# A change to a kernel

A Trainium2 kernel in Tile. Each change is traced through the code before it is run; then its result is given, and at the end why.

## The inputs

From the reference program:

~~~python
D_MODEL = 1024
BATCH = 1
SEQ = 1024
DEPTH = 1
DEC_BATCH = 1
DEC_SEQ = 64
PAST_LEN = 128
CHUNK = 64
Q_BLOCK = 128
A_HEADS = 4
A_HEAD_DIM = 128
A_WIDTH = A_HEADS * A_HEAD_DIM
B_HEADS = 4
B_HEAD_DIM = 64
B_WIDTH = B_HEADS * B_HEAD_DIM
C_GROUPS = 4
C_GROUP_DIM = 64
C_WIDTH = C_GROUPS * C_GROUP_DIM
POOL_WINDOWS = (2, 4, 8, 16)
POOL_STATE = 15
D_MIX = A_WIDTH + B_WIDTH + C_WIDTH
SPLIT_SIZES = (A_WIDTH, A_WIDTH, A_WIDTH, A_WIDTH, B_WIDTH, B_WIDTH, B_WIDTH, B_WIDTH, C_WIDTH, C_WIDTH)
D_IN = 4 * A_WIDTH + 4 * B_WIDTH + 2 * C_WIDTH
N_MEM = 256
X_HEADS = 4
X_HEAD_DIM = D_MODEL // X_HEADS
EPS = 1e-6
kernel_name = 'hybrid_stream_encoder_step'
F32 = jnp.float32
_drawn_inputs = setup_inputs
def setup_inputs(seed: int = 0) -> dict:
    key = jax.random.key(seed)
    ks = jax.random.split(key, 24)
    def nrm(k, shape, scale=1.0):
        return jax.random.normal(k, shape, F32) * scale
    def gain(k, shape, s=0.05):
        return 1.0 + s * jax.random.normal(k, shape, F32)
    return {
        'x_prompt': nrm(ks[0], (BATCH, SEQ, D_MODEL)),
        'x_sample': nrm(ks[1], (DEC_BATCH, DEC_SEQ, D_MODEL)),
        'mem_prompt': nrm(ks[2], (BATCH, N_MEM, D_MODEL)),
        'cache_sb_k': nrm(ks[3], (DEPTH, DEC_BATCH, PAST_LEN, B_HEADS, B_HEAD_DIM)),
        'cache_sb_v': nrm(ks[4], (DEPTH, DEC_BATCH, PAST_LEN, B_HEADS, B_HEAD_DIM)),
        'state_hgrn': nrm(ks[5], (DEPTH, DEC_BATCH, A_HEADS, A_HEAD_DIM, A_HEAD_DIM), 0.3),
        'state_pool': nrm(ks[6], (DEPTH, DEC_BATCH, POOL_STATE, C_WIDTH)),
        'cache_mem_k': nrm(ks[7], (DEPTH, DEC_BATCH, N_MEM, X_HEADS, X_HEAD_DIM)),
        'cache_mem_v': nrm(ks[8], (DEPTH, DEC_BATCH, N_MEM, X_HEADS, X_HEAD_DIM)),
        'norm_mix_pre': gain(ks[9], (DEPTH, D_MODEL)),
        'norm_mix_post': gain(ks[10], (DEPTH, D_MODEL)),
        'w_in': nrm(ks[11], (DEPTH, D_MODEL, D_IN), D_MODEL ** -0.5),
        'hgrn_lb_logits': nrm(ks[12], (DEPTH, A_WIDTH), 0.5),
        'hgrn_onorm_g': gain(ks[13], (DEPTH, A_WIDTH)),
        'w_pool': nrm(ks[14], (DEPTH, C_GROUPS, C_GROUP_DIM, C_GROUP_DIM), C_GROUP_DIM ** -0.5),
        'pool_scale': gain(ks[15], (DEPTH, C_WIDTH), 0.1),
        'w_out': nrm(ks[16], (DEPTH, D_MIX, D_MODEL), D_MIX ** -0.5),
        'norm_x_pre': gain(ks[17], (DEPTH, D_MODEL)),
        'norm_x_post': gain(ks[18], (DEPTH, D_MODEL)),
        'norm_mem': gain(ks[19], (DEPTH, D_MODEL)),
        'w_xq': nrm(ks[20], (DEPTH, D_MODEL, D_MODEL), D_MODEL ** -0.5),
        'w_xk': nrm(ks[21], (DEPTH, D_MODEL, D_MODEL), D_MODEL ** -0.5),
        'w_xv': nrm(ks[22], (DEPTH, D_MODEL, D_MODEL), D_MODEL ** -0.5),
        'w_xo': nrm(ks[23], (DEPTH, D_MODEL, D_MODEL), D_MODEL ** -0.5),
    }
def setup_inputs(seed=0):
    import zlib
    import numpy as np
    out = dict(_drawn_inputs(seed))
    spreads = {}
    factors = {'cache_sb_k': 3.301, 'state_hgrn': 7.858}
    for name, (base, spread) in spreads.items():
        noise = np.random.default_rng([zlib.crc32(name.encode()), seed]).standard_normal(out[name].shape)
        drawn = base * np.exp(spread * noise) if base else spread * noise
        out[name] = __import__('jax').numpy.asarray(drawn.astype(out[name].dtype))
    for name, factor in factors.items():
        out[name] = (out[name] * factor).astype(out[name].dtype)
    return out
~~~

## The kernel

This version passes the check below. Parts that the changes do not touch are left out, as marked.

~~~python
from contextlib import ExitStack
import concourse.bass as bass
import concourse.tile as tile
from concourse import mybir
from concourse.masks import make_identity
from concourse._compat import with_exitstack
F32 = mybir.dt.float32
F32R = mybir.dt.float32r
BF16 = mybir.dt.bfloat16
AF = mybir.ActivationFunctionType
ALU = mybir.AluOpType
AX = mybir.AxisListType
P = 128
D = 1024
KT = D // P
SEQ = 1024
SMP = 64
T = SEQ + SMP
NT = 9
NMEM = 256
EPS = 1e-6
QSCALE = 128 ** -0.5
NEG = -1e30
PIECES = ((0, 3), (3, 6), (6, 8))
CHUNKS = ((0, 384), (384, 384), (768, 320))
URGENT = 1500
TABLE = {AF.Exp: 0, AF.Sigmoid: 2, AF.Ln: 5, AF.Silu: 18}
LEVELS = (64, 32, 16, 8, 4, 2)
FINE = (16, 8, 4, 2)
KEYS = SEQ + P + SMP
XT = 5
WARM = 14
COL = dict(aq=0, af=512, ai=1024, ag=1536, bq=2048, bk=2304, bv=2560, bg=2816, cu=3072, cg=3328)
def _rows(i):
    return P if i < 8 else SMP
class Sched:
    class Task:
        def __init__(self, gen, name, slack=0.0):
            self.gen, self.name, self.dep, self.wait = gen, name, {}, None
            self.slack = slack
    def __init__(self):
        self.t = dict(PE=0.0, ACT=0.0, DVE=0.0, POOL=0.0)
        self.tasks, self.cur, self.done = [], None, {}
    def op(self, eng, cost):
        d = self.cur.dep if self.cur is not None else {}
        start = max([self.t[eng]] + [v for e, v in d.items() if e != eng])
        self.t[eng] = start + cost
        d[eng] = start + cost
        return d[eng]
    def fresh(self, **dep):
        self.cur.dep = dict(dep)
    def spawn(self, gen, name, slack=0.0):
        t = Sched.Task(gen, name, slack)
        t.dep = dict(self.cur.dep) if self.cur is not None else {}
        self.tasks.insert(len(self.tasks) - 1 if self.tasks else 0, t)
    def ready(self, t):
        if t.wait is not None:
            if t.wait not in self.done:
                return None
            return max([self.done[t.wait]] + [v for e, v in t.dep.items() if e != "PE"]) + t.slack
        return max([0.0] + [v for e, v in t.dep.items() if e != "PE"]) + t.slack
    def run(self, main):
        self.tasks.append(Sched.Task(main, "main"))
        while self.tasks:
            best, when = None, None
            for t in self.tasks:
                r = self.ready(t)
                if r is None:
                    continue
                if r <= self.t["PE"]:
                    best = t
                    break
# ... lines 73 to 75 left out
            if best.wait is not None:
                best.dep["EV"] = self.done[best.wait]
                best.wait = None
            self.cur = best
            try:
                best.wait = next(best.gen)
            except StopIteration:
                self.done[best.name] = max([0.0] + list(best.dep.values()))
                self.tasks.remove(best)
            self.cur = None
@with_exitstack
def hybrid_step(
    ctx: ExitStack,
    tc: tile.TileContext,
    x_prompt, x_sample, mem_prompt, cache_sb_k, cache_sb_v, state_hgrn, state_pool,
# ... lines 91 to 94 left out
):
    nc = tc.nc
    PE, ACT, DVE, POOL, SP = nc.tensor, nc.scalar, nc.vector, nc.gpsimd, nc.sync
    xp, xs = x_prompt[0], x_sample[0]
    def xrows(i):
        return xp[i * P:(i + 1) * P, :] if i < 8 else xs[:, :]
    def yrows(i):
        return y_prompt[0, i * P:(i + 1) * P, :] if i < 8 else y_sample[0]
    class TP:
        def __init__(self, name, side):
            self.cm = tc.tile_pool(name=name, bufs=1, side=side, reuse_waits="tile")
            self.p = self.cm.__enter__()
        def __call__(self, shape, dt, tag, bufs=1):
            return self.p.tile(shape, dt, tag=tag, name=tag, bufs=bufs)
        def close(self):
            self.cm.__exit__(None, None, None)
    const = TP("const", "left")
    keep = TP("keep", "left")
    wpool = TP("wpool", "right")
    ps = ctx.enter_context(tc.tile_pool(name="ps", bufs=1, space=bass.MemoryType.PSUM))
    dram = ctx.enter_context(tc.tile_pool(name="scratch", bufs=1, space=bass.MemoryType.DRAM))
    x1d = dram.tile([T, D], F32, name="x1d")
    mkd = dram.tile([D, NMEM], F32, name="mkd")
    mvd = dram.tile([NMEM, D], F32, name="mvd")
    sch = Sched()
    cur = {}
    def ps_mm():
        return ps.tile([P, 512], F32, tag="mm", name="mm", bufs=3)
    def ps_tp():
        return ps.tile([P, 512], F32, tag="tp", name="tp", bufs=2)
    def ps_hg():
        return ps.tile([P, 512], F32, tag="hg", name="hg", bufs=3)
    def free(ap):
        n = 1
        for d in ap.shape[1:]:
            n *= d
        return n
    def mm(out, lhsT, rhs, start, stop, cost=None):
        n, m = free(rhs), free(lhsT)
        if cost is None:
            if lhsT.dtype == F32:
                cost = 0.04 if m <= 32 and n <= 32 else max(0.125 if m <= 64 else 0.22, n / 600.0)
            else:
                cost = max(0.113 if m > 64 else 0.06, n / 2400.0 + 0.005)
        sch.op("PE", cost)
        PE.matmul(out, lhsT=lhsT, rhs=rhs, start=start, stop=stop, skip_group_check=True)
    def tr(out, in_, n):
        sch.op("PE", 0.11)
        PE.transpose(out, in_, ident[:n, :n])
    def act(out, in_, func, **kw):
        t = TABLE.get(func)
        sw = 1.3 if t is not None and t != cur.get("table") else 0.0
        if t is not None:
            cur["table"] = t
        sch.op("ACT", 0.2 + sw + free(in_) / 1200.0)
        ACT.activation(out, in_, func, **kw)
    def tt(out, a, b, op):
        sch.op("DVE", 0.07 + free(out) / 960.0)
        DVE.tensor_tensor(out=out, in0=a, in1=b, op=op)
    def stt(out, a, s, b, op0, op1):
        sch.op("DVE", 0.07 + free(out) / 960.0)
        DVE.scalar_tensor_tensor(out=out, in0=a, scalar=s, in1=b, op0=op0, op1=op1)
    def tsc(out, a, s, op):
        sch.op("DVE", 0.07 + free(out) / 1920.0)
        DVE.tensor_scalar(out=out, in0=a, scalar1=s, scalar2=None, op0=op)
    def copy(out, a):
        sch.op("DVE", 0.07 + free(out) / 960.0)
        DVE.tensor_copy(out, a)
    def sub(out, a, b):
        tt(out, a, b, ALU.subtract)
    def urgent():
        return tc.high_priority(offset=URGENT)
    with tc.high_priority(offset=10 * URGENT):
        ones = const([P, P], F32, "ones")
        DVE.memset(ones, 1.0)
        ident = const([P, P], F32, "ident")
        make_identity(nc, ident)
        mhalf = const([P, 4], F32, "mhalf")
        POOL.memset(mhalf, -0.5)
    def late_constants():
        identb = const([P, P], BF16, "identb")
        DVE.tensor_copy(identb, ident)
        negmask = const([P, P], BF16, "negmask")
        DVE.memset(negmask, 0.0)
        POOL.affine_select(out=negmask, in_=negmask, pattern=[[-1, P]], compare_op=ALU.is_gt,
                           fill=NEG, base=0, channel_multiplier=1)
        cur["masks"] = (identb, negmask)
        reset = const([P, 512], F32, "reset")
        DVE.memset(reset, 1.0)
        DVE.memset(reset.rearrange("p (c t) -> p c t", t=P)[:, :, 0:1], 0.0)
        blkmask = const([P, 4], F32, "blkmask")
        DVE.memset(blkmask, 0.0)
        for i in range(4):
            DVE.memset(blkmask[32 * i:32 * i + 32, i:i + 1], 1.0)
        fmask = const([P, 6, 32], F32, "fmask")
        DVE.memset(fmask, 0.0)
        for li, b in enumerate(FINE + (1,)):
            v = fmask[0:32, li, :].rearrange("p (n two b) -> p n two b", two=2, b=b)[:, :, 1, :]
            nb = 32 // (2 * b)
            DVE.memset(v, 1.0)
            POOL.affine_select(out=v, in_=v, pattern=[[-2 * b, nb], [0, b]], compare_op=ALU.is_ge,
                               fill=0.0, base=0, channel_multiplier=1)
            POOL.affine_select(out=v, in_=v, pattern=[[2 * b, nb], [0, b]], compare_op=ALU.is_ge,
                               fill=0.0, base=b - 1, channel_multiplier=-1)
        POOL.affine_select(out=fmask[0:32, 5, :], in_=fmask[0:32, 5, :], pattern=[[-1, 32]],
                           compare_op=ALU.not_equal, fill=QSCALE, base=0, channel_multiplier=1)
        for i in range(1, 4):
            POOL.dma_start(fmask[32 * i:32 * i + 32], fmask[0:32])
        invw = const([P, 2], F32, "invw")
        invcnt = const([P, 2, 16], F32, "invcnt")
        for ct in range(2):
            POOL.iota(invcnt[:, ct, :], pattern=[[1, 16]], base=1, channel_multiplier=0,
                      allow_small_or_imprecise_dtypes=True)
            for g in range(2):
                w = float(2 << (2 * ct + g))
                rs = slice(64 * g, 64 * g + 64)
                DVE.memset(invw[rs, ct:ct + 1], 1.0 / w)
                DVE.tensor_scalar(out=invcnt[rs, ct, :], in0=invcnt[rs, ct, :], scalar1=w, scalar2=None, op0=ALU.min)
        DVE.reciprocal(invcnt, invcnt)
        wpl = const([P, 2, P], F32, "wpl")
        DVE.memset(wpl, 0.0)
        for g in range(4):
            rs = slice(64 * (g % 2), 64 * (g % 2) + 64)
            POOL.dma_start(wpl[rs, g // 2, rs], w_pool[0, g])
        onorm = const([P, 4], F32, "onorm")
        POOL.dma_start(onorm, hgrn_onorm_g)
        pscale = const([P, 2], F32, "pscale")
        POOL.dma_start(pscale, pool_scale)
        cur["hgrn"] = (reset, fmask, blkmask, onorm)
        cur["pool"] = (invw, invcnt, wpl, pscale)
    C = keep([P, NT, KT, P], F32, "C")
    def load_gain(pool, src, tag="gain", bufs=1):
        t = pool([P, D], F32, tag, bufs)
        SP.dma_start(t, src[0:1, :].broadcast_to([P, D]))
        return t
    def wload(src):
        raw = wpool([P, KT, P], F32, "wraw", 2)
        SP.dma_start(raw, src)
        return raw
    def split(src, hi, lo):
        act(hi, src, AF.Copy)
        sub(lo, src, hi.bitcast(F32))
    def wblock(src, offset=None, parts=1):
        save, sch.cur = sch.cur, Sched.Task(None, "w")
        with tc.high_priority(offset=URGENT if offset is None else offset):
            raw = wpool([P, KT, P], F32, "wraw", 2)
            hi = wpool([P, KT, P], F32R, "whi", 2)
            lo = wpool([P, KT, P], F32R, "wlo", 2)
            n = KT // parts
            for i in range(parts):
                SP.dma_start(raw[:, i * n:i * n + n], src[:, i * n:i * n + n])
            for i in range(parts):
                split(raw[:, i * n:i * n + n], hi[:, i * n:i * n + n], lo[:, i * n:i * n + n])
        dep, sch.cur = sch.cur.dep, save
        return hi, lo, dict(dep)
    def small():
        return const([P, 8], F32, "small", 8)
    def warm(n):
        t, wz = ps_mm(), ones.bitcast(BF16)
        for _ in range(n):
            sch.op("PE", 0.2)
            PE.matmul(t[:, :256], lhsT=wz[:, :P], rhs=wz, start=True, stop=True, skip_group_check=True)
    def rstd_of(ms, n, w=1, more=None):
        r = small()
        sch.op("POOL", 0.6)
        if more is None:
            POOL.tensor_scalar(out=r[:n, :w], in0=ms, scalar1=EPS, scalar2=None, op0=ALU.add)
        else:
            POOL.tensor_scalar(out=r[:n, :w], in0=ms, scalar1=more, scalar2=EPS, op0=ALU.add, op1=ALU.add)
        POOL.tensor_tensor(out=r[:n, :w], in0=r[:n, :w], in1=mhalf[:n, :w], op=ALU.pow)
        return r
    def norm_rows(src, n, gain, hn, junk=None):
        ms = small()
        act((hn if junk is None else junk)[:n], src, AF.Square, scale=D ** -0.5, accum_out=ms[:n, 0:1])
        r = rstd_of(ms[:n, 0:1], n)
        stt(hn[:n], src, r[:n, 0:1], gain[:n], ALU.mult, ALU.mult)
    def transpose_split(hn, n, half, dhi, dlo, c0):
        pt = ps_tp().rearrange("p (k t) -> p k t", t=P)
        for k in range(4):
            kk = half * 4 + k
            tr(pt[:, k, :n], hn[:n, kk * P:(kk + 1) * P], n)
        ks = slice(half * 4, half * 4 + 4)
        split(pt[:, :, :n], dhi[:, ks, c0:c0 + n], dlo[:, ks, c0:c0 + n])
    def mm3(out, ops, every=0):
        n, cnt = len(ops), 0
        for i, (ahi, alo, bhi, blo) in enumerate(ops):
            mm(out, ahi, bhi, i == 0, False)
            mm(out, ahi, blo, False, False)
            mm(out, alo, bhi, False, i == n - 1)
            cnt += 3
            if every and cnt >= every and i < n - 1:
                cnt = 0
                yield None
    def run(gen):
        for _ in gen:
            pass
    def c_parts(t0, n):
        full = n // P
        out = [(t0 // P, 0, full, P)]
        if n % P:
            out.append((t0 // P + full, full * P, 1, n % P))
        return out
    def hgrn(h, st, hp, hgc):
        yield f"v{h}"
        logf, lnk, q, V = st["logf"], st["lnk"], st["q"], st["V"]
        reset, fmask, blkmask, onorm = hgc
        groups = [(0, 512, P, 0), (512, 512, P, 4), (SEQ, SMP, SMP, 8)]
        S0 = hp([P, P], F32, "S0", 1)
        SP.dma_start(S0, state_hgrn[0, 0, h])
        ctxs = {}
        def prep(gi):
# ... lines 306 to 308 left out
            def g(tag, bufs=1):
                return hp([P, 512], F32, tag, bufs)[:, :width]
            G = g("G", 2)
            sch.op("DVE", 0.07 + width / 480.0)
            DVE.tensor_tensor_scan(G, reset[:, :width], lf, 0.0, ALU.mult, ALU.add)
            M = g("M")
            sub(M, lk, G)
            Gc = G.rearrange("p (c t) -> p c t", t=csz)
            E = {}
            for b in LEVELS:
# ... lines 319 to 322 left out
                ev, gv, mv, qv = [x.rearrange("p (n two b) -> p n two b", two=2, b=b) for x in (e, G, M, qq)]
                ref = gv[:, :, 0, b - 1:b].broadcast_to([P, nb, b])
                tt(ev[:, :, 0, :], mv[:, :, 0, :], ref, ALU.add)
                tt(ev[:, :, 1, :], gv[:, :, 1, :], ref, ALU.subtract)
                act(e, e, AF.Exp)
                stt(ev[:, :, 1, :], ev[:, :, 1, :], QSCALE, qv[:, :, 1, :], ALU.mult, ALU.mult)
                E[b] = e
            k = g("k")
# ... lines 331 to 346 left out
        def pause(us):
            sch.cur.dep["EV"] = sch.t["PE"] + us
            yield None
        def pe1(gi):
# ... lines 351 to 354 left out
            AT = hp([P, 4, P], F32, "AT", 1)
# ... lines 356 to 397 left out
        def pe2a(gi, S):
# ... lines 399 to 405 left out
            for c in range(nch):
# ... lines 407 to 411 left out
                S = Sn
# ... lines 413 to 432 left out
        def pe3(gi):
            t0, width, csz, v0 = groups[gi]
            nch = width // csz
            o_sb = ctxs[gi]["o"]
            pT = ps_tp().rearrange("p (c t) -> p c t", t=P)
            for c in range(nch):
                tr(pT[:, c, :csz], o_sb[:csz, c, :], csz)
            i0 = t0 // P
            cs = C[:, i0:i0 + nch, h, :csz]
            stt(cs, pT[:, :nch, :csz], onorm[:, h:h + 1], cs, ALU.mult, ALU.mult)
# ... lines 443 to 468 left out
    def sb_all(ops, pool):
# ... lines 470 to 509 left out
        def weights_T(u):
# ... lines 511 to 513 left out
            for e in range(2):
                s = u["s"][e]
                pt = ps_tp()
                wT = pool([P, 4, P], F32, "wT", 4)
                for c in range(npc):
                    w = min(P, n - c * P)
                    tr(pt[:w, c * P:c * P + nq], s[:nq, c * P:c * P + w], nq)
                ptv = pt.rearrange("p (c t) -> p c t", t=P)
                if i < 8:
                    act(wT[:, :npc, :], ptv[:, :npc, :], AF.Copy)
                else:
                    act(wT[:, 0, :nq], ptv[:, 0, :nq], AF.Copy)
                    act(wT[:SMP, 1, :nq], ptv[:SMP, 1, :nq], AF.Copy)
                u["wT"].append(wT)
        def values(u):
            (qh, ql), (kh, kl), vb, cv = ops[u["pair"]]
            i, n, nq = u["i"], u["n"], _rows(u["i"])
            npc = (n + P - 1) // P
            po = ps_hg() if u["first"] else u["before"]["po"]
            u["po"] = po
            for c in range(npc):
                for e in range(2):
                    own = slice(64 * e, 64 * e + 64)
                    first, last = u["first"] and c == 0, u["last"] and c == npc - 1
                    if i < 8:
                        mm(po[own, :nq], vb[:, u["s0"] // P + c, own], u["wT"][e][:, c, :], first, last, 0.147)
                    elif c == 0:
                        mm(po[own, :nq], cv[:, own], u["wT"][e][:, 0, :nq], first, last, 0.1)
                    else:
                        mm(po[own, :nq], vb[:SMP, 8, own], u["wT"][e][:SMP, 1, :nq], first, last, 0.1)
            if u["last"]:
                cs = C[:, i, 4 + u["pair"], :nq]
                tt(cs, po[:, :nq], cs, ALU.mult)
                sch.done[("sb", u["pair"], i)] = sch.t["DVE"]
        nu = len(units)
        for k in range(nu + 2):
            if k < nu:
                if units[k]["pair"] == 1 and units[k - 1]["pair"] == 0:
                    yield "bv1"
                ready = dict(sch.cur.dep)
                scores(units[k])
            if 0 <= k - 2 < nu:
# ... lines 556 to 558 left out
            yield None
    def proj(wb, c, hT, every=6):
        t0, n = CHUNKS[c]
        o = ps_mm()
        hhi, hlo = hT[c]
        yield from mm3(o[:, :n], [(wb[0][:, k], wb[1][:, k], hhi[:, k, :n], hlo[:, k, :n]) for k in range(KT)], every)
        cur["o"] = o
    def gate_out(o, k, t0, n):
        for (i0, off, cnt, w) in c_parts(t0, n):
            act(C[:, i0:i0 + cnt, k, :w], o[:, off:off + cnt * w].rearrange("p (i t) -> p i t", t=w), AF.Silu)
    def token_major(src, dst):
        for i0 in range(0, NT, 4):
            pt = ps_tp().rearrange("p (c t) -> p c t", t=P)
            cn = min(NT, i0 + 4) - i0
            n = _rows(i0)
            for i in range(i0, i0 + cn):
                tr(pt[:n, i - i0, :], src[:, i * P:i * P + n], P)
            act(dst[:n, i0:i0 + cn, :], pt[:n, :cn, :], AF.Copy)
    def main():
        big = TP("hT", "left")
        hT = [(big([P, KT, n], F32R, f"hhi{c}"), big([P, KT, n], F32R, f"hlo{c}")) for c, (_, n) in enumerate(CHUNKS)]
        pool = TP("start", "right")
        names = [("mk", i) for i in range(KT)] + [("cu", 0), ("cu", 1)] + [("mv", i) for i in range(KT)]
        for h in range(4):
            names += [("af", h), ("aq", h), ("ai", h), ("ag", h)]
        names += [("cg", 0), ("cg", 1), ("bg", 0), ("bg", 1)]
        names += [("bq", 0), ("bk", 0), ("bv", 0), ("bq", 1), ("bk", 1), ("bv", 1)]
        wq = {}
        def prefetch(i):
            if i < len(names):
                kind, j = names[i]
                src = w_xk[j] if kind == "mk" else w_xv[j] if kind == "mv" else w_in[COL[kind] // P + j]
                wq[i] = wblock(src, 0 if i < 2 else None, 2 if i == 0 else 1)
        xts = {}
        tiles = [("mem", i) for i in range(2)] + [("x", i) for i in range(NT)]
        def load_tile(ti):
            if ti < len(tiles):
                kind, i = tiles[ti]
                xts[ti] = pool([P, D], F32, "xt", XT)
                n = P if kind == "mem" else _rows(i)
                SP.dma_start(xts[ti][:n], mem_prompt[0, i * P:(i + 1) * P, :] if kind == "mem" else xrows(i))
        def prep_all():
            sch.fresh()
            gT = pool([P, KT], F32, "gT")
            with urgent():
                pg = ps_hg()
                for k in range(KT):
                    mm(pg[:, k:k + 1], gmrow[:, k * P:(k + 1) * P], ones[0:1, 0:1], True, True)
                copy(gT, pg[:, :KT])
                for i in range(2):
                    warm(3 if i else 0)
                    for half in range(2):
                        pt = ps_tp().rearrange("p (k t) -> p k t", t=P)
                        for k in range(4):
                            kk = half * 4 + k
                            tr(pt[:, k], xts[i][:, kk * P:(kk + 1) * P], P)
                        ks, ts_ = slice(half * 4, half * 4 + 4), slice(i * P, (i + 1) * P)
                        if i == 0:
                            for k in range(4):
                                kk = half * 4 + k
                                act(mhi[:, kk, ts_], pt[:, k], AF.Copy, scale=gT[:, kk:kk + 1])
                                stt(mlo[:, kk, ts_], pt[:, k], gT[:, kk:kk + 1], mhi[:, kk, ts_].bitcast(F32),
                                    ALU.mult, ALU.subtract)
                        else:
                            xg = pool([P, 4, P], F32, "xg", 1)
                            tt(xg, pt, gT[:, ks].unsqueeze(2).broadcast_to([P, 4, P]), ALU.mult)
                            split(xg, mhi[:, ks, ts_], mlo[:, ks, ts_])
                warm(4)
            sch.done["mem"] = max(sch.cur.dep.values())
            yield None
            with urgent():
                pr = ps_tp()
                for i in range(2):
                    ms = small()
                    act(pool([P, D], BF16, "junk", 2), xts[i], AF.Square, scale=D ** -0.5, accum_out=ms[:, 0:1])
                    load_tile(i + XT)
                    r = rstd_of(ms[:, 0:1], P)
                    dg = pool([P, P], F32, "dg", 2)
                    tsc(dg, ident, r[:, 0:1], ALU.mult)
                    mm(pr[:, i * P:(i + 1) * P], ones, dg, True, True)
                act(rbm, pr[:, :NMEM], AF.Copy)
            sch.done["rbm"] = max(sch.cur.dep.values())
            for hf in range(2):
                cs = slice(hf * 512, hf * 512 + 512)
                pg = ps_hg()
                mm(pg, ones[32:33, :], g1row[:, cs], True, True)
                act(g1[:, cs], pg, AF.Copy)
            yield None
            for ti, (kind, i) in list(enumerate(tiles))[2:]:
                sch.fresh()
                n = _rows(i)
                x = xts[ti]
                norm_rows(x[:n], n, g1, x, pool([P, D], BF16, "junk", 2))
                yield None
                for half in range(2):
                    transpose_split(x, n, half, *hT[i // 3], (i % 3) * P)
                load_tile(ti + XT)
                if i == i // 3 * 3 + 2:
                    sch.done[("x", i // 3)] = max(sch.cur.dep.values())
                yield None
        mhi = pool([P, KT, NMEM], F32R, "mhi")
        mlo = pool([P, KT, NMEM], F32R, "mlo")
        rbm = pool([P, NMEM], F32, "rbm")
        g1 = pool([P, D], F32, "g1")
        rows = pool([33, D], F32, "rows")
        gmrow, g1row = rows[0:1], rows[32:33]
        with tc.high_priority(offset=10 * URGENT):
            ACT.dma_start(gmrow, norm_mem)
            ACT.dma_start(g1row, norm_mix_pre)
        load_tile(0)
        load_tile(1)
        prefetch(0)
        load_tile(2)
        prefetch(1)
        for i in range(3, XT):
            load_tile(i)
        warm(WARM)
        sch.spawn(prep_all(), "prep")
        pad = 16
        so = pad + SEQ + pad
        tot = so + SMP
        us = []
        def pooled(j, u):
            invw, invcnt, wpl, pscale = cur["pool"]
            for (c0, dst) in ((pad + SEQ - 15, p_pool), (so + SMP - 15, s_pool)):
                SP.dma_start(dst[j * P:(j + 1) * P, :], u[:, c0:c0 + 15])
            s1 = pool([P, tot], F32, "s1", 1)
            s2 = pool([P, tot], F32, "s2", 1)
            lo = 1
            tt(s1[:, lo:], u[:, lo:], u[:, lo - 1:tot - 1], ALU.add)
            a, b = s1, s2
            shift = 2
            nlev = 2 * j + 1
            for lev in range(nlev):
                lo += shift
                if lev == nlev - 1:
                    tt(b[64:P, lo:], a[64:P, lo:], a[64:P, lo - shift:tot - shift], ALU.add)
                    copy(b[0:64, lo:], a[0:64, lo:])
                else:
                    tt(b[:, lo:], a[:, lo:], a[:, lo - shift:tot - shift], ALU.add)
                a, b = b, a
                shift *= 2
            stt(b[:, 0:SEQ], a[:, pad:pad + SEQ], invw[:, j:j + 1], u[:, pad:pad + SEQ], ALU.mult, ALU.subtract)
            tt(b[:, 0:16], a[:, pad:pad + 16], invcnt[:, j, :], ALU.mult)
            sub(b[:, 0:16], b[:, 0:16], u[:, pad:pad + 16])
            stt(b[:, SEQ:T], a[:, so:so + SMP], invw[:, j:j + 1], u[:, so:so + SMP], ALU.mult, ALU.subtract)
            yield None
            for (t0, n) in CHUNKS:
                y = ps_hg()
                mm(y[:, :n], wpl[:, j, :], b[:, t0:t0 + n], True, True)
                for (i0, off, cnt, w) in c_parts(t0, n):
                    tsc(C[:, i0:i0 + cnt, 6 + j, :w],
                        y[:, off:off + cnt * w].rearrange("p (i t) -> p i t", t=w), pscale[:, j:j + 1], ALU.mult)
        def pool_all():
            yield from pooled(0, us[0])
            yield from pooled(1, us[1])
        st, sbops = {}, {}
        for bi, (kind, j) in enumerate(names):
            if (kind, j) == ("cu", 0):
                wbs = [wq.pop(bi), wq.pop(bi + 1)]
                for c, (t0, n) in enumerate(CHUNKS):
                    n1 = min(n, SEQ - t0)
                    for j in range(2):
                        sch.fresh(**wbs[j][2])
                        yield ("x", c)
                        yield from proj(wbs[j], c, hT)
                        with urgent():
                            copy(us[j][:, pad + t0:pad + t0 + n1], cur["o"][:, :n1])
                            if n1 < n:
                                copy(us[j][:, so:so + SMP], cur["o"][:, n1:n])
                    if c == 1:
                        prefetch(bi + 2)
                        prefetch(bi + 3)
                sch.spawn(pool_all(), "pool1")
            if kind == "cu":
                continue
            wb = wq.pop(bi)
            prefetch(bi + 2)
            if bi == 2:
                late_constants()
                for j2 in range(2):
                    u = pool([P, tot], F32, "u", 2)
                    DVE.memset(u[:, 0:pad], 0.0)
                    DVE.memset(u[:, pad + SEQ:pad + SEQ + 1], 0.0)
                    POOL.dma_start(u[:, so - 15:so], state_pool[j2 * P:(j2 + 1) * P, :])
                    us.append(u)
            sch.fresh(**wb[2])
            yield None
            if kind in ("mk", "mv"):
                if kind == "mv" and j >= 2:
                    yield f"mv{j - 2}"
                if (kind, j) == ("mk", 0):
                    yield "mem"
                o = ps_mm()
                yield from mm3(o[:, :NMEM], [(wb[0][:, k], wb[1][:, k], mhi[:, k, :], mlo[:, k, :])
                                             for k in range(KT)], 6)
                rs = slice(j * P, (j + 1) * P)
                raw = pool([P, NMEM], F32, "mraw", 2)
                yield "rbm"
                with urgent():
                    tt(raw, o[:, :NMEM], rbm, ALU.mult)
                if kind == "mk":
                    SP.dma_start(p_mem_k[rs, :], raw)
                    SP.dma_start(mkd[rs, :], raw)
                else:
                    def mv_out(raw, rs):
                        yield None
                        pt = ps_tp().rearrange("p (c t) -> p c t", t=P)
                        for mt in range(2):
                            tr(pt[:, mt, :], raw[:, mt * P:(mt + 1) * P], P)
                        tm = pool([P, 2, P], F32, "mtm", 2)
                        act(tm, pt[:, 0:2, :], AF.Copy)
                        SP.dma_start(p_mem_v[0, 0].rearrange("(i p) h d -> p i (h d)", p=P)[:, :, rs], tm)
                        SP.dma_start(mvd[:, rs].rearrange("(i p) c -> p i c", p=P), tm)
                    sch.spawn(mv_out(raw, rs), f"mv{j}")
                if (kind, j) == ("mv", KT - 1):
                    yield "prep"
                    yield "pool1"
# ... lines 777 to 780 left out
            if kind == "af":
                if j >= 2:
                    yield f"hgrn{j - 2}"
                L = pool([P, T], F32, "L", 2)
# ... lines 785 to 787 left out
            elif kind == "ai":
# ... lines 789 to 791 left out
                V = pool([P, NT, P], F32, "V", 1)
# ... lines 793 to 795 left out
            elif kind == "bk":
                kh = pool([P, KEYS], F32R, "kh", 2)
                kl = pool([P, KEYS], F32R, "kl", 2)
                ck = pool([P, P], F32, "ck", 1)
                SP.dma_start(ck, cache_sb_k[j * P:(j + 1) * P, :])
                split(ck, kh[:, SEQ:SEQ + P], kl[:, SEQ:SEQ + P])
                kr = pool([P, T], F32, "kr", 1)
            elif kind == "bv":
# ... lines 804 to 807 left out
            for c, (t0, n) in enumerate(CHUNKS):
                sch.fresh(**wb[2])
                yield ("x", c)
                sch.fresh(**wb[2])
                yield from proj(wb, c, hT)
                o = cur["o"]
                n1 = min(n, SEQ - t0)
                with urgent():
                    if kind == "af":
                        act(L[:, t0:t0 + n], o[:, :n], AF.Abs)
# ... lines 818 to 849 left out
                def v_tm(vT, V, j):
                    yield None
                    if j >= 1:
                        yield f"hgrn{j - 1}"
                    token_major(vT, V)
# ... lines 855 to 873 left out
                def bv_tm(vr, vb, j, ops):
                    yield None
                    token_major(vr, vb)
                    cs = slice(j * P, (j + 1) * P)
                    SP.dma_start(p_sb_v[0, 0].rearrange("(i p) h d -> p i (h d)", p=P)[:, :, cs], vb[:, 0:8, :])
                    SP.dma_start(s_sb_v[0, 0].rearrange("p h d -> p (h d)")[:, cs], vb[0:SMP, 8, :])
# ... lines 880 to 882 left out
                    def sb_task(pool):
                        yield "bv0"
                        yield from sb_all(sbops, pool)
                    sch.spawn(sb_task(pool), "sb")
        big.close()
        big = TP("wout", "left")
        def load_wide(src, tiles, blocks):
            save, sch.cur = sch.cur, Sched.Task(None, "w")
            hi, lo = tiles
            for i, cb in enumerate(blocks):
                with urgent():
                    raw = wload(src[cb])
                    cs = slice(i * P, (i + 1) * P)
                    act(hi[:, :, cs], raw, AF.Copy)
                    sub(lo[:, :, cs], raw, hi[:, :, cs].bitcast(F32))
            dep, sch.cur = dict(sch.cur.dep), save
            return dep
# ... lines 900 to 912 left out
            def prep_h2(hT):
                for i in range(NT):
                    n = _rows(i)
                    sch.fresh()
                    yield ("x1", i)
                    hn = wpool([P, D], F32, "wraw", 2)
                    norm_rows(C[:n, i].rearrange("p k t -> p (k t)"), n, g3, hn)
                    yield None
                    for half in range(2):
                        transpose_split(hn, n, half, hT[i // 3][0], hT[i // 3][1], (i % 3) * P)
                    if i % 3 == 2:
                        sch.done[("h2", i // 3)] = max(sch.cur.dep.values())
            sch.spawn(prep_h2(h2["hT"]), "h2", 2.0)
        def side(i, res):
            n = _rows(i)
            with urgent():
                ahi = wpool([P, KT, P], F32R, "whi", 2)
                alo = wpool([P, KT, P], F32R, "wlo", 2) if n == P else ahi[:, :, n:]
                split(C[:, i, :, :n], ahi[:, :, :n], alo)
                SP.dma_start(C[:n, i].rearrange("p k t -> p (k t)"), res)
            return ahi, alo, dict(sch.cur.dep)
# ... lines 934 to 996 left out
        def softmax_rows(sc, n):
            mx = small()
            sch.op("DVE", 0.07 + 256 / 960.0)
            DVE.tensor_reduce(out=mx[:n, 0:1], in_=sc, axis=AX.X, op=ALU.max, negate=True)
            e = xq([P, NMEM], F32, "e", 4)
            act(e[:n], sc, AF.Exp, bias=mx[:n, 0:1], accum_out=mx[:n, 1:2])
            sch.op("DVE", 0.07)
            DVE.reciprocal(mx[:n, 2:3], mx[:n, 1:2])
            tsc(e[:n], e[:n], mx[:n, 2:3], ALU.mult)
            return e
# ... lines 1007 to 1113 left out
_INS = ['x_prompt', 'x_sample', 'mem_prompt', 'cache_sb_k', 'cache_sb_v', 'state_hgrn', 'state_pool',
        'cache_mem_k', 'cache_mem_v', 'norm_mix_pre', 'norm_mix_post', 'w_in', 'hgrn_onorm_g',
        'w_pool', 'pool_scale', 'w_out', 'norm_x_pre', 'norm_x_post', 'norm_mem', 'w_xq', 'w_xk', 'w_xv', 'w_xo']
_OUTS = [((1, 1024, 1024), 'float32'), ((1, 64, 1024), 'float32'),
# ... lines 1118 to 1136 left out
def lay_out(i, a):
    import numpy as np
    if i in (2, 8):
        a = a.T.reshape(1, 1, a.shape[1], 4, 64)
    elif i in (5, 11):
        a = a.T.reshape(1, 1, 15, 256)
    elif i == 6:
        a = a.T.reshape(1, 1, NMEM, 4, 256)
    return np.ascontiguousarray(a)
def kernel(**inputs):
# ... lines 1147 to 1153 left out
    for name in _INS:
        a = lay_in(name, _np.asarray(inputs[name]))
        arrays[f"in_{name}_dram"] = a
        args.append(nc.dram_tensor(f"in_{name}_dram", a.shape, _mybir.dt.from_np(a.dtype), kind="ExternalInput").ap())
    for i, (shape, dtype) in enumerate(_OUTS):
        dt = _mybir.dt.from_np(_np.dtype(dtype))
        args.append(nc.dram_tensor(f"out_{i}_dram", shape, dt, kind="ExternalOutput").ap())
# ... lines 1161 to 1165 left out
~~~

## The check

Each version is built for the chip and then run in the instruction-level simulator with its race detector on. The run must end, and the outputs must be finite and agree with the reference within bounds. A version can fail by a data race, a semaphore race, a deadlock, NaN or inf, wrong values, a read of memory that it has not written, or a refusal by the build. The simulator fills memory that was never written with NaN and refuses most reads of bytes that still belong to an earlier tile. Tile gives a tile its slot at its first write; tiles of one tag take their slots in the order in which the code first writes them, while other ready work may be reordered; a deadlock over slots is found when the kernel is built.

## Change 1, to the kernel above

~~~diff
--- before.py
+++ after.py
@@ -137,7 +137,7 @@
             else:
                 cost = max(0.113 if m > 64 else 0.06, n / 2400.0 + 0.005)
         sch.op("PE", cost)
-        PE.matmul(out, lhsT=lhsT, rhs=rhs, start=start, stop=stop, skip_group_check=True)
+        cur['PE'] = PE.matmul(out, lhsT=lhsT, rhs=rhs, start=start, stop=stop, skip_group_check=True)
     def tr(out, in_, n):
         sch.op("PE", 0.11)
         PE.transpose(out, in_, ident[:n, :n])
@@ -147,10 +147,10 @@
         if t is not None:
             cur["table"] = t
         sch.op("ACT", 0.2 + sw + free(in_) / 1200.0)
-        ACT.activation(out, in_, func, **kw)
+        cur['ACT'] = ACT.activation(out, in_, func, **kw)
     def tt(out, a, b, op):
         sch.op("DVE", 0.07 + free(out) / 960.0)
-        DVE.tensor_tensor(out=out, in0=a, in1=b, op=op)
+        cur['DVE'] = DVE.tensor_tensor(out=out, in0=a, in1=b, op=op)
     def stt(out, a, s, b, op0, op1):
         sch.op("DVE", 0.07 + free(out) / 960.0)
         DVE.scalar_tensor_tensor(out=out, in0=a, scalar=s, in1=b, op0=op0, op1=op1)
@@ -171,9 +171,7 @@
         make_identity(nc, ident)
         mhalf = const([P, 4], F32, "mhalf")
         POOL.memset(mhalf, -0.5)
-    def late_constants():
         identb = const([P, P], BF16, "identb")
-        DVE.tensor_copy(identb, ident)
         negmask = const([P, P], BF16, "negmask")
         DVE.memset(negmask, 0.0)
         POOL.affine_select(out=negmask, in_=negmask, pattern=[[-1, P]], compare_op=ALU.is_gt,
@@ -198,8 +196,6 @@
                                fill=0.0, base=b - 1, channel_multiplier=-1)
         POOL.affine_select(out=fmask[0:32, 5, :], in_=fmask[0:32, 5, :], pattern=[[-1, 32]],
                            compare_op=ALU.not_equal, fill=QSCALE, base=0, channel_multiplier=1)
-        for i in range(1, 4):
-            POOL.dma_start(fmask[32 * i:32 * i + 32], fmask[0:32])
         invw = const([P, 2], F32, "invw")
         invcnt = const([P, 2, 16], F32, "invcnt")
         for ct in range(2):
@@ -209,10 +205,18 @@
                 w = float(2 << (2 * ct + g))
                 rs = slice(64 * g, 64 * g + 64)
                 DVE.memset(invw[rs, ct:ct + 1], 1.0 / w)
-                DVE.tensor_scalar(out=invcnt[rs, ct, :], in0=invcnt[rs, ct, :], scalar1=w, scalar2=None, op0=ALU.min)
-        DVE.reciprocal(invcnt, invcnt)
         wpl = const([P, 2, P], F32, "wpl")
         DVE.memset(wpl, 0.0)
+    def late_constants():
+        DVE.tensor_copy(identb, ident)
+        for ct in range(2):
+            for g in range(2):
+                rs = slice(64 * g, 64 * g + 64)
+                DVE.tensor_scalar(out=invcnt[rs, ct, :], in0=invcnt[rs, ct, :], scalar1=float(2 << (2 * ct + g)),
+                                  scalar2=None, op0=ALU.min)
+        DVE.reciprocal(invcnt, invcnt)
+        for i in range(1, 4):
+            POOL.dma_start(fmask[32 * i:32 * i + 32], fmask[0:32])
         for g in range(4):
             rs = slice(64 * (g % 2), 64 * (g % 2) + 64)
             POOL.dma_start(wpl[rs, g // 2, rs], w_pool[0, g])
@@ -234,17 +238,13 @@
     def split(src, hi, lo):
         act(hi, src, AF.Copy)
         sub(lo, src, hi.bitcast(F32))
-    def wblock(src, offset=None, parts=1):
+    def wblock(src, offset=None):
         save, sch.cur = sch.cur, Sched.Task(None, "w")
         with tc.high_priority(offset=URGENT if offset is None else offset):
-            raw = wpool([P, KT, P], F32, "wraw", 2)
+            raw = wload(src)
             hi = wpool([P, KT, P], F32R, "whi", 2)
             lo = wpool([P, KT, P], F32R, "wlo", 2)
-            n = KT // parts
-            for i in range(parts):
-                SP.dma_start(raw[:, i * n:i * n + n], src[:, i * n:i * n + n])
-            for i in range(parts):
-                split(raw[:, i * n:i * n + n], hi[:, i * n:i * n + n], lo[:, i * n:i * n + n])
+            split(raw, hi, lo)
         dep, sch.cur = sch.cur.dep, save
         return hi, lo, dict(dep)
     def small():
@@ -253,7 +253,7 @@
         t, wz = ps_mm(), ones.bitcast(BF16)
         for _ in range(n):
             sch.op("PE", 0.2)
-            PE.matmul(t[:, :256], lhsT=wz[:, :P], rhs=wz, start=True, stop=True, skip_group_check=True)
+            cur['PE'] = PE.matmul(t[:, :256], lhsT=wz[:, :P], rhs=wz, start=True, stop=True, skip_group_check=True)
     def rstd_of(ms, n, w=1, more=None):
         r = small()
         sch.op("POOL", 0.6)
@@ -583,12 +583,19 @@
             names += [("af", h), ("aq", h), ("ai", h), ("ag", h)]
         names += [("cg", 0), ("cg", 1), ("bg", 0), ("bg", 1)]
         names += [("bq", 0), ("bk", 0), ("bv", 0), ("bq", 1), ("bk", 1), ("bv", 1)]
-        wq = {}
+        wq, first = {}, []
         def prefetch(i):
             if i < len(names):
                 kind, j = names[i]
                 src = w_xk[j] if kind == "mk" else w_xv[j] if kind == "mv" else w_in[COL[kind] // P + j]
-                wq[i] = wblock(src, 0 if i < 2 else None, 2 if i == 0 else 1)
+                if i < 2:
+                    wq[i] = [wpool([P, KT, P], F32, "wraw", 2), wpool([P, KT, P], F32R, "whi", 2),
+                             wpool([P, KT, P], F32R, "wlo", 2), {}]
+                    first.append(wq[i])
+                    for ks in (slice(0, 4), slice(4, 8)):
+                        SP.dma_start(wq[i][0][:, ks], src[:, ks])
+                else:
+                    wq[i] = wblock(src)
         xts = {}
         tiles = [("mem", i) for i in range(2)] + [("x", i) for i in range(NT)]
         def load_tile(ti):
@@ -600,37 +607,61 @@
         def prep_all():
             sch.fresh()
             gT = pool([P, KT], F32, "gT")
-            with urgent():
+            def mem_T(i, half):
+                pt = ps_tp().rearrange("p (k t) -> p k t", t=P)
+                for k in range(4):
+                    kk = half * 4 + k
+                    tr(pt[:, k], xts[i][:, kk * P:(kk + 1) * P], P)
+                return pt
+            with urgent(), tc.manual_schedule(engines={PE.engine, ACT.engine, DVE.engine}):
+                warm(WARM)
                 pg = ps_hg()
                 for k in range(KT):
                     mm(pg[:, k:k + 1], gmrow[:, k * P:(k + 1) * P], ones[0:1, 0:1], True, True)
                 copy(gT, pg[:, :KT])
-                for i in range(2):
-                    warm(3 if i else 0)
-                    for half in range(2):
-                        pt = ps_tp().rearrange("p (k t) -> p k t", t=P)
-                        for k in range(4):
-                            kk = half * 4 + k
-                            tr(pt[:, k], xts[i][:, kk * P:(kk + 1) * P], P)
-                        ks, ts_ = slice(half * 4, half * 4 + 4), slice(i * P, (i + 1) * P)
-                        if i == 0:
-                            for k in range(4):
-                                kk = half * 4 + k
-                                act(mhi[:, kk, ts_], pt[:, k], AF.Copy, scale=gT[:, kk:kk + 1])
-                                stt(mlo[:, kk, ts_], pt[:, k], gT[:, kk:kk + 1], mhi[:, kk, ts_].bitcast(F32),
-                                    ALU.mult, ALU.subtract)
-                        else:
-                            xg = pool([P, 4, P], F32, "xg", 1)
-                            tt(xg, pt, gT[:, ks].unsqueeze(2).broadcast_to([P, 4, P]), ALU.mult)
-                            split(xg, mhi[:, ks, ts_], mlo[:, ks, ts_])
+                warm(2)
+                pts = [mem_T(0, 0), mem_T(0, 1)]
+                for half in range(2):
+                    for k in range(4):
+                        kk = half * 4 + k
+                        act(mhi[:, kk, 0:P], pts[half][:, k], AF.Copy, scale=gT[:, kk:kk + 1])
+                        stt(mlo[:, kk, 0:P], pts[half][:, k], gT[:, kk:kk + 1], mhi[:, kk, 0:P].bitcast(F32),
+                            ALU.mult, ALU.subtract)
                 warm(4)
+                pts = [mem_T(1, 0), mem_T(1, 1)]
+                warm(8)
+                xgs = []
+                for half in range(2):
+                    ks = slice(half * 4, half * 4 + 4)
+                    xg = pool([P, 4, P], F32, "xg", 2)
+                    tt(xg, pts[half], gT[:, ks].unsqueeze(2).broadcast_to([P, 4, P]), ALU.mult)
+                    xgs.append(xg)
+                wraw, whi, wlo, _ = first[0]
+                act(whi[:, 0:4], wraw[:, 0:4], AF.Copy)
+                for half in range(2):
+                    ks = slice(half * 4, half * 4 + 4)
+                    act(mhi[:, ks, P:NMEM], xgs[half], AF.Copy)
+                    sub(mlo[:, ks, P:NMEM], xgs[half], mhi[:, ks, P:NMEM].bitcast(F32))
+                    if half == 0:
+                        act(whi[:, 4:8], wraw[:, 4:8], AF.Copy)
+                        sub(wlo[:, 0:4], wraw[:, 0:4], whi[:, 0:4].bitcast(F32))
+                sub(wlo[:, 4:8], wraw[:, 4:8], whi[:, 4:8].bitcast(F32))
+                last = [cur["PE"], cur["ACT"], cur["DVE"]]
+            def behind():
+                st = ExitStack()
+                for ins in last:
+                    st.enter_context(tc.issue_after(ins.ins))
+                return st
+            cur["behind"] = behind
             sch.done["mem"] = max(sch.cur.dep.values())
             yield None
-            with urgent():
+            with urgent(), behind():
+                split(*first[1][:3])
+                first[1][3].update(sch.cur.dep)
                 pr = ps_tp()
                 for i in range(2):
                     ms = small()
-                    act(pool([P, D], BF16, "junk", 2), xts[i], AF.Square, scale=D ** -0.5, accum_out=ms[:, 0:1])
+                    act(pool([P, D], BF16, "junk", 1), xts[i], AF.Square, scale=D ** -0.5, accum_out=ms[:, 0:1])
                     load_tile(i + XT)
                     r = rstd_of(ms[:, 0:1], P)
                     dg = pool([P, P], F32, "dg", 2)
@@ -638,17 +669,19 @@
                     mm(pr[:, i * P:(i + 1) * P], ones, dg, True, True)
                 act(rbm, pr[:, :NMEM], AF.Copy)
             sch.done["rbm"] = max(sch.cur.dep.values())
-            for hf in range(2):
-                cs = slice(hf * 512, hf * 512 + 512)
-                pg = ps_hg()
-                mm(pg, ones[32:33, :], g1row[:, cs], True, True)
-                act(g1[:, cs], pg, AF.Copy)
+            with behind():
+                for hf in range(2):
+                    cs = slice(hf * 512, hf * 512 + 512)
+                    pg = ps_hg()
+                    mm(pg, ones[32:33, :], g1row[:, cs], True, True)
+                    act(g1[:, cs], pg, AF.Copy)
             yield None
             for ti, (kind, i) in list(enumerate(tiles))[2:]:
                 sch.fresh()
                 n = _rows(i)
                 x = xts[ti]
-                norm_rows(x[:n], n, g1, x, pool([P, D], BF16, "junk", 2))
+                with behind():
+                    norm_rows(x[:n], n, g1, x, pool([P, D], BF16, "junk", 1))
                 yield None
                 for half in range(2):
                     transpose_split(x, n, half, *hT[i // 3], (i % 3) * P)
@@ -672,7 +705,6 @@
         prefetch(1)
         for i in range(3, XT):
             load_tile(i)
-        warm(WARM)
         sch.spawn(prep_all(), "prep")
         pad = 16
         so = pad + SEQ + pad
@@ -732,10 +764,11 @@
                 sch.spawn(pool_all(), "pool1")
             if kind == "cu":
                 continue
-            wb = wq.pop(bi)
+            wb = wq.pop(bi)[-3:]
             prefetch(bi + 2)
             if bi == 2:
-                late_constants()
+                with cur["behind"]():
+                    late_constants()
                 for j2 in range(2):
                     u = pool([P, tot], F32, "u", 2)
                     DVE.memset(u[:, 0:pad], 0.0)
~~~

### Trace

1. Hunks in order.
- `mm`, `act`, `tt`, `warm` store the returned instruction in `cur`.
- Memsets, selects and iotas for `negmask`, `reset`, `blkmask`, `fmask`, `invw`, `invcnt`, `wpl` move to the opening block; `late_constants` keeps the `identb` copy, the `min`, the reciprocal and the DMAs.
- `wblock` loses `parts`; tags `wraw`, `whi`, `wlo`, 2 slots each.
- `prefetch(0)`, `prefetch(1)` make three tiles each and issue only two half DMAs into `wraw`.
- `prep_all` puts its first part under `tc.manual_schedule` for PE, ACT, DVE: `warm` (tag `mm`, 3 slots), `pg` (`hg`), four `tp` tiles (2 slots), `xg` with 2 slots, and the split of block 0.
- `behind()` adds issue edges; block 1 is split in the second part; `junk` drops to 1 slot.
- `warm(WARM)` moves; `wq.pop(bi)[-3:]`; `late_constants` runs under `behind`.

2. Constants. Does a moved line read something not yet written? `invcnt` is written by `POOL.iota` early, then `min` and reciprocal late with the same `2 << (2 * ct + g)`: 2, 4, 8, 16. The `fmask` replication follows the selects; the `w_pool` DMAs follow `DVE.memset(wpl, 0.0)`. `cur["masks"] = (identb, negmask)` holds an unwritten `identb` until `bi == 2`; the attention task is spawned in the `bv` blocks, far later. `cur["pool"]` is set at `bi == 2` and first used after `bi` 8.

3. `[-3:]` gives `[whi, wlo, {}]` for blocks 0 and 1 and the whole 3-tuple otherwise. `wb[2]` feeds only the cost model.

4. Trace order is set by `Sched`, so it is run by hand. `main` starts: `prefetch(0)` and `prefetch(1)` make tiles whi0, wlo0, whi1, wlo1 and write none of them; they write wraw0 and wraw1. `sch.spawn(prep_all(), "prep")` only inserts the generator in front of `main`; nothing of it is traced. `main` goes on with no `yield` into the loop at `bi = 0`: `wb = wq.pop(bi)[-3:]`, then `prefetch(bi + 2)`, which is `wblock(src)`: `raw = wload(src)` (wraw2) and `split(raw, hi, lo)` (whi2, wlo2). The first `yield None` comes after that. In the passing code `wblock` wrote whi0 and whi1 inside `prefetch`, so the write order was 0, 1, 2. Now whi2 and wlo2 are the first written tiles of their tags in code order.

5. The rest of the opening order. After the yield, `prep` is first in the list with ready time 0, and `sch.t["PE"]` is 0, so the manual block is traced: `act(whi[:, 0:4], wraw[:, 0:4], AF.Copy)` writes whi0. It yields. Lines 73 to 75, which choose when no task is ready at once, are left out. `prep` has ACT and DVE times ending at the same value as `sch.done["mem"]`. `main` has empty deps, runs and yields `"mem"`, then is ready at `done["mem"]`. Whichever is picked, `main` cannot pass `yield "rbm"` until the second part of `prep` has run `split(*first[1][:3])`. So whi1 is written before `bi = 1` calls `prefetch(3)`, and before its own matmuls. The write order of `whi` and `wlo` is 2, 0, 1, 3; for `wraw` it is 0, 1, 2, 3.

6. Can that order be met with the slots? `wraw` has 2 slots, taken by wraw0 and wraw1. The DMA into wraw2 needs one released. wraw0 is released after its readers: the two `act(whi[:, ...], wraw[:, ...])` and two `sub(wlo[:, ...], wraw[:, ...], ...)` lines, which are the first writes of whi0 and wlo0. wraw1 is released after `split(*first[1][:3])`, the first write of whi1. Tiles of one tag are first written in code order, so whi0 and whi1 both come after whi2. whi2 is written by `act(hi, src, AF.Copy)` reading wraw2. The chain: whi2 needs wraw2, wraw2 needs wraw0 or wraw1 free, both need whi0 or whi1 written, both need whi2 written. No other reader or line frees a `wraw` slot. The cycle is closed and does not depend on timing.

7. Does `manual_schedule` break it? It covers the instructions traced inside the block; the split of block 2 lies outside and earlier. The Trainium skill does not say how it treats slot order. If it let whi0 take its slot first, a second bind would remain to test: whi0 in one slot, then whi2 before whi1 takes the other; whi1 waits for the `mk` 0 matmuls to release whi0. Those need `mhi`, `mlo`, whi0 and wlo0, so they run; `rbm` shares no data with the split. That path would pass, so the finding rests on the stated first-write order, which names no exception.

8. PSUM inside the manual block. `mm` tag: `warm(WARM)`, `warm(2)`, `warm(4)`, `warm(8)` make four tiles on 3 slots; the fourth reuses the first, whose only accessors are earlier PE writes. `tp`: `mem_T(0,0)`, `mem_T(0,1)` fill both slots; `mem_T(1,0)` waits for the four `act`/`stt` pairs on half 0, which precede it in the written order and need only `mem_T(0,0)` and `gT`. `act` and `stt` read one bank from two engines; the Trainium skill, PSUM page, counts read against read as a collision, and here each `stt` reads the `mhi` slice its `act` wrote, while Tile serializes same-bank pairs within a tensor. `tt(xg, pts[half], gT...)` has one PSUM input, which is legal.

9. Coverage. `mhi`/`mlo` columns 0:128 for `kk` 0 to 7 come from the first loop, 128:256 from `ks` 0:4 and 4:8. whi0 halves are each written before the `sub` that reads them: 0:4 before the loop, 4:8 at `half == 0`. Both `xg` tiles are live together on 2 slots.

10. `junk` with 1 slot: each tile has one ACT write and no reader, so the next waits only for that write. Space: `xg` adds 4·128·4 = 2048 bytes, `junk` drops 1024·2 = 2048 bytes; net zero.

11. `behind()`. `last` holds the final `warm(8)` matmul, the `act` on `mhi[:, 4:8, P:NMEM]` and the closing `sub` (through `tt`). All edges point back to the manual block. `cur["behind"]` is set in the first part of `prep`, before `bi == 2`. `load_tile` inside it issues on SP, which has no edge.

12. Weighing. Constants, coverage, PSUM slots and space close. One fault stands: `prefetch(2)` is traced before the splits of blocks 0 and 1, giving the slot cycle of step 6 between `wraw` and `whi`/`wlo`. It holds on every schedule and would be found at build time, ahead of any run-time fault. The remaining doubt is the treatment of slot order under `manual_schedule` (step 7). The forecast is a deadlock over slots.

Verdict before the run: it deadlocks (chance of passing: 27 in 100).

### Result

The version deadlocked.

~~~text
DeadlockException: Deadlock detected!
Tile wraw_166 (needed by I-167, InstDMACopy from kernel.py::236) is waiting for a slot of tag 'wraw' (without tag= or offset=, a tile's tag is its name) of pool 'wpool' (bufs=2); all of that tag's slots are held by wraw_150, wraw_157.
Tile xt_272 (needed by I-273, InstDMACopy from kernel.py::606) is waiting for a slot of tag 'xt' (without tag= or offset=, a tile's tag is its name) of pool 'start' (bufs=5); all of that tag's slots are held by xt_146, xt_148, xt_155, xt_162, xt_164.
If the tiles on a line above must be live at the same time, raise bufs= for their tag or give some of them another tag.
  line 1194, in kernel: with _tile.TileContext(nc) as tc:
~~~

## Trying a fix

Step 6 found this cycle. `wraw_166` is wraw2, held off by `wraw_150` and `wraw_157`, blocks 0 and 1. `xt_272`, from `load_tile(5)`, is a consequence: the `Square` that frees `xt_146` stands behind the manual block. The repair must trace `prefetch(2)` after both splits.

~~~diff
--- before.py
+++ after.py
@@ -766,5 +766,6 @@
                 continue
             wb = wq.pop(bi)[-3:]
-            prefetch(bi + 2)
+            if bi > 0:
+                prefetch(bi + 2)
             if bi == 2:
                 with cur["behind"]():
@@ -789,4 +790,6 @@
                 raw = pool([P, NMEM], F32, "mraw", 2)
                 yield "rbm"
+                if bi == 0:
+                    prefetch(bi + 2)
                 with urgent():
                     tt(raw, o[:, :NMEM], rbm, ALU.mult)
~~~

`main` passes `yield "rbm"` only after `prep_all` has traced both splits, so `whi`, `wlo` and `wraw` are all first written in order 0, 1, 2, 3. Block 2 then needs the splits of blocks 0 and 1 and the `mk` 0 matmuls, all traced earlier. `wq[2]` exists before it is popped, and no space is added. The remaining risk is a fault hidden so far in the manual block or its issue edges. Chance of passing: 80 in 100.

The patched version passed the check.

The run confirms that tracing block 2's `wblock` behind `yield "rbm"` lets the build order the tiles and that the outputs agree; the patched version was not run on a chip. The patch cures the fault. The try's sentence that the repair must trace `prefetch(2)` after both splits is too strict: with `prefetch(2)` traced after the split of block 0 alone, `whi0` and `wlo0` come before `whi2` and `wlo2`, and this cycle is open too; no run tested that. The patch gives up only the early trace of block 2, whose load and split are now traced after the `mk` 0 matmuls; every other `prefetch` keeps its place. The manual block and its `behind()` edges passed unchanged, though no run tested them alone.

## Why change 1 failed

The check's stated rule decides: tiles of one tag are first written in the order in which the code writes them. When a tag is full, the readers of one holder must be able to run before the next load. Readers traced after that load may still run before it if they are ready. Here they could not: they make the first writes of `whi` and `wlo` tiles whose place is after `whi2` and `wlo2`, and those two wait for that load.

Before the change `wblock` loaded and split each block inside its own `prefetch`, so each slot of `wraw` already had its readers when the next load was traced.

On a chip. The build stops while the instructions are being ordered, so no program exists and nothing reaches a chip.

The trace in hindsight. Steps 4 and 6 decided it and hold. The ids agree with the order: the waiting `wraw` tile is the third of its tag, made after five `xt` tiles.

The build was refused with `manual_schedule` in place, so it did not break the cycle of step 6. Step 7's "That path would pass" is untested. Step 5 touched left-out scheduler lines, but the write order 2, 0, 1, 3 follows from `yield "rbm"`. Step 2's placing of the attention task rested partly on left-out lines. Step 3 is wrong on one detail: the dict of block 1 is no longer empty when `wq.pop(1)` runs, because `first[1][3].update(sch.cur.dep)` is traced before `main` passes `yield "rbm"`; it feeds only the cost model, so the forecast is not touched. The trace did not foresee the `xt` wait, which went away with the cycle. The PSUM, coverage and space findings of steps 8 to 10 agree with the pass of the patched version, and no second fault showed.

To carry over. When a prefetch keeps its load but its consumer moves into a generator that is traced later, run the yields by hand and list the first-write order per tag. Then check, for each load that waits for a slot, that at least one holder's readers can run first: none of them may make a first write whose place in its own tag comes after a write that needs that load. Tracing the load after those readers is one way to get this.
